# A change to a kernel

A Trainium2 kernel in raw Bass. Each change is traced through the code before it is run; then its result is given, and at the end why.

## The inputs

From the reference program:

~~~python
D_MODEL = 1024
BATCH = 1
SEQ = 512
DEPTH = 2
N_MIXERS = 2
N_A_LAYERS = (DEPTH + 1) // 2
N_B_LAYERS = DEPTH // 2
EPS = 1e-6
HG_HEADS = 6
HG_KDIM = 128
HG_VDIM = 128
HG_CHUNK = 64
HG_F = HG_HEADS * HG_KDIM
HG_V = HG_HEADS * HG_VDIM
MLA_HEADS = 6
MLA_Q_LORA = 384
MLA_KV_LORA = 256
MLA_NOPE = 128
MLA_ROPE = 64
MLA_QK = MLA_NOPE + MLA_ROPE
MLA_VDIM = 128
ROPE_THETA = 10000.0
Q_BLOCK = 128
MEM_LEN = 256
MEM_HEADS = 4
MEM_HDIM = 64
MEM_W = MEM_HEADS * MEM_HDIM
MIX_W = 768
OUT_W = MIX_W + MEM_W
HG_IN_W = 2 * HG_F + 2 * HG_V + MEM_W
MLA_IN_W = MLA_Q_LORA + MLA_KV_LORA + MLA_ROPE + MEM_W
D_FF = 2816
CONV_W = 3
DEPTH_2 = 1
CTX_LEN = 256
GRID_W = 64
W_CONV = 512
W_FNO = 512
N_FGROUPS = 4
N_HEADS = 8
HEAD_DIM = 64
W_ATTN = N_HEADS * HEAD_DIM
WIN_H = 8
WIN_W = 16
Q_BLOCK_W = 16
K_BLOCK_W = 2 * WIN_W
N_BRANCH = 3
NEG_INF = -1e30
D_IN = 4 * W_CONV + 2 * W_FNO + 4 * W_ATTN + N_BRANCH * D_MODEL
KV_LO = 4 * W_CONV + 2 * W_FNO + W_ATTN
def setup_inputs(seed=0):
    out = dict(first_inputs(seed))
    for name, value in second_inputs(seed + 1).items():
        if name != "x":
            out[name + "_2"] = value
    return out
def setup_inputs(seed=0):
    import zlib
    import numpy as np
    out = dict(_drawn_inputs(seed))
    spreads = {}
    factors = {'mix_norm_g': 3.416,
     'ffn_norm_g': 2.847,
     'mem_norm_g': 8.0,
     'mem_q_norm_g': 8.0,
     'mem_k_norm_g': 8.0,
     'conv_b': 2.941,
     'hg_lb_logits': 2.729,
     'hg_out_norm_g': 4.768,
     'mla_qa_norm_g': 8.0,
     'mla_kva_norm_g': 8.0,
     'mla_q_norm_g': 8.0,
     'mla_k_norm_g': 8.0,
     'ctx_2': 8.0,
     'c_ctx_2': 3.944,
     'norm_g_2': 5.454,
     'b_ada_2': 8.0,
     'b_in_2': 8.0,
     'b_conv_2': 64.0,
     'rpb_2': 200.0,
     'w_br_c_2': 2.769}
    for name, (base, spread) in spreads.items():
        noise = np.random.default_rng([zlib.crc32(name.encode()), seed]).standard_normal(out[name].shape)
        drawn = base * np.exp(spread * noise) if base else spread * noise
        out[name] = __import__('jax').numpy.asarray(drawn.astype(out[name].dtype))
    for name, factor in factors.items():
        out[name] = (out[name] * factor).astype(out[name].dtype)
    return out
~~~

## The kernel

This version passes the check below. Parts that the changes do not touch are left out, as marked.

~~~python
from contextlib import ExitStack
import numpy as np
import concourse.bass as bass
from concourse import mybir
from concourse.alu_op_type import AluOpType as ALU
F32, F32R, U32, I32 = mybir.dt.float32, mybir.dt.float32r, mybir.dt.uint32, mybir.dt.int32
ACT = mybir.ActivationFunctionType
AX = mybir.AxisListType.X
P, T, D, KC = 128, 512, 1024, 8
NMEM = 256
FF = 2816
FC = FF // P
# ... lines 13 to 18 left out
S_M = 0
S_Z0 = S_M + 4
S_O0 = S_Z0 + 13
S_U0 = S_O0 + 4
S_D0 = S_U0 + 22
S_Z1 = S_D0 + 16
S_UQ = S_Z1 + 4
S_UKV = S_UQ + 3
S_O1 = S_UKV + 3
S_U1 = S_O1 + 4
S_D1 = S_U1 + 22
S_QKV = S_D1 + 16
S_GC = S_QKV + 8
# ... lines 32 to 35 left out
S_F = S_BA + 2
S_GF = S_F + 4
S_BF = S_GF + 4
S_O2 = S_BF + 2
# ... lines 40 to 62 left out
class Chain:
    def __init__(self, eng, sem):
        self.eng, self.sem, self.n = eng, sem, 0
    def __call__(self, ins):
        self.n += 1
        ins.then_inc(self.sem, 1)
        self.eng.wait_ge(self.sem, self.n)
def build(nc, dr, out):
    KB = 1024
    base = 16512
    RAW, WHI, WLO, HR, XT, CONST, SCR, WORK = (base + KB * k for k in (0, 16, 32, 48, 80, 96, 106, 118))
    def at(name, off, shape, dt=F32):
# ... lines 75 to 79 left out
    hh = at("hh", HR, [P, KC, T], F32R)
    hl = at("hl", HR + 16 * KB, [P, KC, T], F32R)
# ... lines 82 to 92 left out
    def w(name, kb, shape, dt=F32):
        return at(name, WORK + int(kb * KB), shape, dt)
# ... lines 95 to 126 left out
    wq, wk, wcz, wvr = (w(n, k, [P, 4, T]) for n, k in (("wq", 0), ("wk", 8), ("wcz", 16), ("wvr", 24)))
    vtok = w("vtok", 32, [P, 8, T])
    wkc, wvc, vct = w("wkc", 48, [P, 4, NMEM]), w("wvc", 52, [P, 4, NMEM]), w("vct", 56, [P, 2, T])
    wbias = w("wbias", 60, [P, 8, 8, 48])
    wbm = w("wbm", 72, [P, 4, NMEM])
    pr2 = w("pr2", 76, [P, 3, T])
# ... lines 133 to 140 stand in the diff
    sig = w("sig", 48, [P, KC, T])
    atmp = w("atmp", 16, [P, 2, T])
    az = w("az", 20, [P, 2, T])
    acc2 = w("acc2", 24, [P, 2, T])
# ... lines 145 to 151 left out
    ps = nc.alloc_psum_tensor("ps", [P, 8, T], F32)
    def cc(name, a=0, n=None):
        return con[:, COFF[name] + a:COFF[name] + a + (n or dict(CON)[name])]
# ... lines 155 to 162 left out
    with ExitStack() as ctx:
# ... lines 164 to 166 left out
        hi_ready, lo_ready = sem("hi_ready"), sem("lo_ready")
        used = sem("used")
        emptied = sem("emptied")
        x_in, c_in, m_in = sem("x_in"), sem("c_in"), sem("m_in")
        tr, ev = sem("tr"), sem("ev")
        sq_ready, sq_added, sum_ready, rstd_ready = sem("sq_ready"), sem("sq_added"), sem("sum_ready"), sem("rstd_ready")
        msq_ready, msq_added = sem("msq_ready"), sem("msq_added")
        t_ready, thi_ready, split_done = sem("t_ready"), sem("thi_ready"), sem("split_done")
# ... lines 175 to 187 left out
        q_act, q_dve = sem("q_act"), sem("q_dve")
        ctx_in, b_in, dft_in = sem("ctx_in"), sem("b_in"), sem("dft_in")
        vt_c, vt_tr, vt_ev = sem("vt_c"), sem("vt_tr"), sem("vt_ev")
# ... lines 191 to 194 left out
        Q_MEM = 0
        Q_H0 = Q_MEM + 16
        Q_Y0 = Q_H0 + 8
        Q_F0 = Q_Y0 + 8
        Q_H1 = Q_F0 + 8
        Q_C1 = Q_H1 + 8
        Q_Y1 = Q_C1 + 5
        Q_F1 = Q_Y1 + 8
        Q_H2 = Q_F1 + 8
# ... lines 204 to 206 left out
        Q_BF = Q_BA + 4
        Q_M2 = Q_BF + 4
# ... lines 209 to 222 left out
        def _(sp):
            sp.dma_start(xtok[:], dr["x"].rearrange("a (t p) d -> p (a t) d", p=P)).then_inc(x_in, 16)
            def load(s, src):
                if s >= 2:
                    sp.wait_ge(lo_ready, s - 1)
                wd = src.shape[1]
                sp.dma_start(wraw[:, s % 2, 0:wd], src).then_inc(raw_ready[s % 2], 16)
            def load_many(s0, n, dram):
                wd = dram.shape[2]
                i0 = 0
# ... lines 233 to 235 left out
                with sp.Fori(0, (n - i0) // 2) as i:
                    for u in range(2):
                        s = s0 + i0 + u
                        src = dram[bass.ds(2 * i + (i0 + u), 1), :, :].rearrange("a p n -> (a p) n")
                        sp.wait_ge(lo_ready, 2 * i + (s - 1))
                        sp.dma_start(wraw[:, s % 2, 0:wd], src).then_inc(raw_ready[s % 2], 16)
            load_many(0, S_O0, dr["w0"])
            sp.wait_ge(used, S_O0)
            for a in range(NADA):
                if a >= 4:
                    sp.wait_ge(ada_used, a - 3)
                sp.dma_start(ada[:, a % 4, :], dr["wada"][a]).then_inc(ada_in[a % 4], 16)
# ... lines 248 to 254 left out
        def _(pe):
            mm = nc.tensor.matmul
            def three(o, wsl, asl, K, moving_w=False):
                for k in range(K):
                    for n, (a, b) in enumerate(((0, 0), (0, 1), (1, 0))):
                        l, r = (wsl(a, k), asl(b, k)) if not moving_w else (asl(b, k), wsl(a, k))
                        last = mm(o, l, r, start=(k == 0 and n == 0), stop=(k == K - 1 and n == 2))
                return last
            def wv(par, cols, width=256, off=0, n=P):
# ... lines 264 to 273 stand in the diff
                if m == 0:
                    return
                if m == 1:
                    for u in range(2):
                        s = S + i0 + u
                        pe.wait_ge(emptied, max(s - lead, S))
                        pe.wait_ge(lo_ready, s + 1)
                        body(s % 2).then_inc(used, 1)
                    return
                with pe.Fori(0, m) as i:
                    for u in range(2):
                        s = S + i0 + u
                        pe.wait_ge(emptied, 2 * i + (s - lead))
                        pe.wait_ge(lo_ready, 2 * i + (s + 1))
                        body(s % 2).then_inc(used, 1)
            def plain(par, act=None, K=8):
                a = act or hv_()
                for b in range(2):
                    last = three(ps[:, 2 * par + b, :], wv(par, 256, off=b * P), a, K)
                return last
            pe.wait_ge(c_in, 32)
            pe.wait_ge(m_in, 16)
            for n in range(4):
                if n >= 2:
                    pe.wait_ge(ev, n - 1)
                for j in range(4):
                    k, mt = 2 * n + j // 2, j % 2
                    last = nc.tensor.transpose(ps[:, 4 + n % 2, j * P:(j + 1) * P], mtok[:, mt, k * P:(k + 1) * P], cc("ident"))
                last.then_inc(tr, 1)
            pe.wait_ge(x_in, 16)
            for n in range(8):
                if n == 2:
                    pe.wait_ge(msq_added, 8)
                    mm(ps[:, 6, 0:NMEM], cc("ones"), msq[:, 2, :], start=True, stop=True).then_inc(sum_ready, 1)
                pe.wait_ge(ev, n + 3)
                for tt in range(4):
                    last = nc.tensor.transpose(ps[:, 4 + n % 2, tt * P:(tt + 1) * P], xtok[:, tt, n * P:(n + 1) * P], cc("ident"))
                last.then_inc(tr, 1)
            def norm_sum(n):
                pe.wait_ge(sq_added, 8 * n + 8)
                mm(ps[:, 7, :], cc("ones"), sqacc, start=True, stop=True).then_inc(sum_ready, 1)
            norm_sum(0)
            def mem_proj(l):
# ... lines 317 to 319 left out
                pe.wait_ge(split_done, Q_MEM + 8 * l + 8)
                pe.wait_ge(lo_ready, s + 1)
                for b in range(2):
                    last = three(ps[:, 2 * (s % 2), b * NMEM:(b + 1) * NMEM], wv(s % 2, 256, off=b * P), act, 8)
                last.then_inc(used, 1)
                s += 1
                pe.wait_ge(lo_ready, s + 1)
# ... lines 327 to 329 left out
                last.then_inc(used, 1)
# ... lines 331 to 333 left out
            def hn_sums(r, mats):
                if r >= 2:
                    pe.wait_ge(hn_rstd, r - 1)
                for j, m in enumerate(mats):
                    i = HN_AT[r] + j
                    pe.wait_ge(hn_sq, i + 1)
                    lhs, rhs = m(i)
                    mm(ps[:, 4 + r % 2, :], lhs, rhs, start=(j == 0), stop=(j == len(mats) - 1)).then_inc(hn_mm, 1)
            def whole(name):
# ... lines 343 to 350 stand in the diff
                                 lambda a, k: (hh, hl)[a][:, k, tt * P:(tt + 1) * P], 8, moving_w=True)
                return last
            slot_loop(S_Z0 + 6, 3, tok_major)
            slot_loop(S_Z0 + 9, 4, plain)
# ... lines 355 to 364 left out
            for hf in range(2):
                pe.wait_ge(g_dve, 3)
                if hf == 0:
                    pe.wait_ge(emptied, S_O0)
# ... lines 369 to 393 left out
                    last = nc.tensor.transpose(ps[:, n % 2, c * P:(c + 1) * P], hKL[:, n, c * P:(c + 1) * P], cc("ident"))
# ... lines 395 to 436 left out
                            last = nc.tensor.transpose(ps[:, b, j * P:(j + 1) * P], prs[kind][:, u % 3, j * P:(j + 1) * P], cc("ident"))
# ... lines 438 to 446 left out
            def mem_attention(l, q, kmm, vmm):
# ... lines 448 to 451 left out
                def pv(g, b):
                    for h in (2 * g, 2 * g + 1):
                        for c in range(2):
                            last = mm(ps[64 * (h % 2):64 * (h % 2) + 64, b, :], vmm[:, c, h * 64:(h + 1) * 64],
                                      pts[l][h % 2][:, c, :], start=(c == 0), stop=(c == 1))
                    return last
                prs["mem"] = (pr0, pr1)[l]
                r = (H_QM0, H_QM1)[l]
                attention("mem", (A_M0, A_M1)[l], (G_M0, G_M1)[l], scores, pv, lambda: pe.wait_ge(hn_done, r + 2))
# ... lines 461 to 472 stand in the diff
                    for n in range(2):
                        s = S_D + 2 * n
                        pe.wait_ge(emptied, 4 * i + (s - 2))
                        for hf in range(2):
                            pe.wait_ge(lo_ready, 4 * i + (s + hf + 1))
                            par = (s + hf) % 2
                            for k in range(11):
                                for m, (a, b) in enumerate(((0, 0), (0, 1), (1, 0))):
                                    last = mm(ps[:, n, :], (whi, wlo)[a][:, par, k * P:(k + 1) * P],
                                              (gh, gl)[b][:, 11 * hf + k, :],
                                              start=(hf == 0 and k == 0 and m == 0), stop=(hf == 1 and k == 10 and m == 2))
# ... lines 484 to 491 stand in the diff
            def uq(par):
                for b in range(3):
                    last = three(ps[:, b, :], wv(par, 384, off=b * P), hv_(), 3)
                return last
            slot_loop(S_UQ, 3, uq, lead=0)
            pe.wait_ge(split_done, Q_C1 + 5)
# ... lines 498 to 505 left out
            def half(h, rhs):
                r = slice(64 * (h % 2), 64 * (h % 2) + 64)
                return lambda i: (con[r, COFF["ones"]:COFF["ones"] + P], rhs[r, :])
            for h in range(HH):
                hn_sums(H_Q1 + h, [whole("ones"), half(h, sqr[:, 0, :])])
                if h % 2 == 1:
# ... lines 512 to 514 left out
                    mm(ps[:, 6, :], cc("rot"), mqr[:, h // 2, :], start=True, stop=True).then_inc(rot_mm, 1)
            pe.wait_ge(kq_ready, 1)
            pe.wait_ge(rot_rd, 3)
            mm(ps[:, 6, :], cc("rot"), z1[:, 5, :], start=True, stop=True).then_inc(rot_mm, 1)
# ... lines 519 to 530 left out
            def mla_pv(h, b):
                for i in range(4):
                    t = slice(i * P, (i + 1) * P)
                    for j in range(i + 1):
                        last = mm(ps[:, b, t], mv[:, j, h * P:(h + 1) * P], pt1[h % 2][:, j, t], start=(j == 0), stop=(j == i))
# ... lines 536 to 581 stand in the diff
                q = wq[r, h // 2, cb * P:(cb + 1) * P]
                ks = wk[r, h // 2, :].rearrange("p (r c) -> p r c", c=64)[:, :, KCS[cb]:KCS[cb] + 32]
                mm(ps[:, b, 0:256].rearrange("p (r c) -> p r c", c=32), q, ks, start=True, stop=True)
                return mm(ps[:, b, 256:512], q, wkc[r, h // 2, :], start=True, stop=True)
# ... lines 586 to 594 left out
            def win_ready():
                pe.wait_ge(vt_ev, 12)
                pe.wait_ge(emptied, S_GC)
# ... lines 598 to 600 left out
            def branch(S, q):
                pe.wait_ge(split_done, q + 4)
                for s in (S, S + 1):
                    pe.wait_ge(emptied, max(S, s - 1))
                    pe.wait_ge(lo_ready, s + 1)
                    for b in range(4):
                        last = three(ps[:, 4 * (s % 2) + b, :], wv(s % 2, 512, off=b * P),
                                     lambda a, k: (bh, bl)[a][:, k, :], 4)
                    last.then_inc(used, 1)
# ... lines 610 to 624 left out
            for g in range(4):
# ... lines 626 to 628 left out
                for tt in range(4):
                    for i in range(2):
                        last = mm(ps[:, 6 + g % 2, :], xc[:, tt, g, i * P:(i + 1) * P], dft[:, 4 * i + tt, :],
                                  start=(tt == 0 and i == 0), stop=(tt == 3 and i == 1))
# ... lines 633 to 640 stand in the diff
                tt, q = n // 2, n % 2
                if n >= 2:
                    pe.wait_ge(y_ev, n - 1)
                for i in range(4):
                    k = 4 * q + i
                    last = nc.tensor.transpose(ps[:, n % 2, i * P:(i + 1) * P], yT[:, k, tt * P:(tt + 1) * P], cc("ident"))
                last.then_inc(y_tr, 1)
        @block.gpsimd
        def _(pool):
            def lo(s, i=None):
                n = s + 1 if i is None else 2 * i + (s + 1)
                pool.wait_ge(hi_ready, n)
                nc.gpsimd.tensor_tensor(wlo[:, s % 2, :], wraw[:, s % 2, :], whi[:, s % 2, :].bitcast(F32),
                                        ALU.subtract).then_inc(lo_ready, 1)
# ... lines 655 to 672 left out
            for n in range(32):
                cb, h = n // 8, n % 8
                if n == 0:
                    pool.wait_ge(b_in, 128)
                if n >= 4:
                    pool.wait_ge(mx_ready, A_W + n - 3)
                off = (0, -8, -8, -16)[cb] + 16
# ... lines 680 to 684 left out
        def _(act):
            A = nc.scalar.activation
            link = Chain(act, ch_act)
            state = {"conv": 0, "q": 0, "ada": False}
            act.dma_start(con[:], dr["con"]).then_inc(c_in, 16)
            act.dma_start(vec[:], dr["vec"]).then_inc(c_in, 16)
            act.dma_start(mtok[:], dr["mem"].rearrange("a (t p) d -> p (a t) d", p=P)).then_inc(m_in, 16)
            nc.scalar.preload_act_table_set("natural_log_exp_and_others")
            def conv(s, i=None, step=2):
                k = 0 if i is None else i
                h = step // 2
                if s >= 2 or i is not None:
                    act.wait_ge(used, k * step + (s - 1))
                act.wait_ge(raw_ready[s % 2], k * (16 * h) + 16 * (s // 2 + 1))
                A(whi[:, s % 2, :], wraw[:, s % 2, :], ACT.Copy).then_inc(hi_ready, 1)
            def conv_upto(n):
                while state["conv"] <= min(n, NS - 1):
                    conv(state["conv"])
                    state["conv"] += 1
            def hi(dst, src=None, wd=T):
                q = state["q"]
                act.wait_ge(t_ready, q + 1)
                A(dst, (src if src is not None else tb[q % 2])[:, 0:wd], ACT.Copy).then_inc(thi_ready, 1)
                state["q"] += 1
            def squares(n, wait):
                for k in range(8):
# ... lines 711 to 714 left out
                    A(tb[k % 2], xT[:, k, :], ACT.Square).then_inc(sq_ready, 1)
            def rnorm(i, src, dst, scale, eps):
                act.wait_ge(sum_ready, i + 1)
                link(A(dst, src, ACT.Ln, bias=eps, scale=scale))
                A(dst, dst, ACT.Exp, scale=-0.5).then_inc(rstd_ready, 1)
# ... lines 720 to 722 left out
            for n in range(8):
                act.wait_ge(ev, n // 2 + 1)
                if n >= 2:
                    act.wait_ge(msq_added, n - 1)
# ... lines 727 to 744 left out
            def hn_ln(r, scale, eps):
# ... lines 746 to 749 left out
                A(rstd, rstd, ACT.Exp, scale=-0.5).then_inc(hn_rstd, 1)
# ... lines 751 to 757 left out
            act.wait_ge(emptied, S_Z0 + 3)
            A(cs, vv("cc", 0, 16), ACT.Silu).then_inc(ada_cs, 1)
            A(hq[:], hq[:], ACT.Silu).then_inc(g_act, 1)
            act.wait_ge(emptied, S_Z0 + 13)
            A(hgate[:], hgate[:], ACT.Silu).then_inc(g_act, 1)
            A(hk[:], hk[:], ACT.Sigmoid).then_inc(g_act, 1)
            nc.scalar.preload_act_table_set("natural_log_exp_and_others")
            act.wait_ge(g_dve, 1)
            A(lbx[:, 0:18], lbx[:, 0:18], ACT.Exp).then_inc(g_act, 1)
            act.wait_ge(g_dve, 2)
            A(hE[:], hb[:], ACT.Ln).then_inc(g_act, 1)
            for j in range(14):
                hf = j % 2
                act.wait_ge(lv_d, j + 1)
                A(hE[:, 3 * hf:3 * hf + 3, :], hE[:, 3 * hf:3 * hf + 3, :], ACT.Exp).then_inc(lv_e, 1)
            act.wait_ge(lv_d, 15)
            A(hE[:], hE[:], ACT.Exp).then_inc(lv_e, 1)
            act.wait_ge(st_k, 1)
            A(hE[:], hb[:], ACT.Exp).then_inc(lv_e, 1)
# ... lines 777 to 779 left out
            for n in range(HH):
                act.wait_ge(st_tr, n + 1)
                A(hkT[:, n, :, :], ps[:, n % 2, 0:3 * P].rearrange("p (c k) -> p c k", k=P), ACT.Copy).then_inc(st_tc, 1)
# ... lines 783 to 791 left out
            def attention(kind, U0, G0, prb, evac, pvbuf, chunk=None):
                us = units(kind)
                for n in range(len(us) + 4):
# ... lines 795 to 802 left out
                    if 2 <= n < len(us) + 2:
# ... lines 804 to 806 left out
                        w_ = pvbuf(m)
                        if w_:
                            act.wait_ge(pv_done, w_)
                        dst, src = evac(m, ps[:, (7, 3)[u % 2], :])
                        A(dst, src, ACT.Copy).then_inc(pt_ready, 1)
# ... lines 812 to 820 left out
            def out_proj(S, n):
                conv_upto(S + 1)
                conv_upto(S + 2)
                for j in range(4):
                    conv_upto(S + j + 1)
                    act.wait_ge(emptied, S + j + 1)
                    for k in (2 * j, 2 * j + 1):
                        i = 8 * n + k
                        act.wait_ge(sq_added, i - 1)
                        A(tb[k % 2], xT[:, k, :], ACT.Square).then_inc(sq_ready, 1)
            out_proj(S_O0, 1)
            nc.scalar.preload_act_table_set("natural_log_exp_and_others")
            rnorm(2, ps[:, 7, :], rstd, 1.0 / D, cc("e1"))
            for k in range(8):
                hi(hh[:, k, :])
# ... lines 836 to 848 stand in the diff
                            wc = cw + 88 + 22 * ab + u
                            A(scr[:, 2 * u + ab, :], ps[:, 2 * par + ab, :], ACT.Identity, bias=vec[:, bass.ds(2 * i + col, 1)],
                              scale=vec[:, bass.ds(2 * i + wc, 1)]).then_inc(f_acc, 1)
                        act.wait_ge(f_conv, 2 * i + (b0 + u + 1))
                        A(scr[:, 2 * u, :], scr[:, 2 * u, :], ACT.Silu).then_inc(f_silu, 1)
# ... lines 854 to 860 stand in the diff
                        conv_upto(S + 2 * k + j)
                    act.wait_ge(emptied, S + 2 * k + 2)
                    i = 8 * n + k
                    act.wait_ge(sq_added, i - 1)
                    A(tb[k % 2], xT[:, k, :], ACT.Square).then_inc(sq_ready, 1)
            ffn_up(S_U0, 0)
            ffn_down(S_D0, 2)
            act.wait_ge(used, S_Z1)
            act.dma_start(posi[:], bass.AP(tensor=dr["pos"].tensor, offset=0, ap=[[0, P], [1, T]])).then_inc(pos_in, 16)
# ... lines 870 to 874 left out
            for j, dst in enumerate((sinT, cosT)):
                act.wait_ge(rp_d, j + 1)
                A(dst[:], posf[:, j, :], ACT.Sin).then_inc(rp_a, 1)
# ... lines 878 to 880 left out
            hn_sq_(H_C1, [(lambda j=j: act.wait_ge(emptied, S_Z1 + j // 2 + 1), z1[:, j, :]) for j in range(3)])
            hn_sq_(H_C1 + 1, [(lambda j=j: act.wait_ge(emptied, S_Z1 + 3), z1[:, 3 + j, :]) for j in range(2)])
# ... lines 883 to 891 left out
            act.wait_ge(emptied, S_O1)
            act.wait_ge(split_done, Q_C1 + 5)
            for h in range(HH):
# ... lines 895 to 897 left out
                A(sqr[r, 0, :], mqr[r, h // 2, :], ACT.Square).then_inc(hn_sq, 1)
                hn_ln(H_Q1 + h, 1.0, cc("e192"))
            for h in range(HH):
                hn_sq_(H_K1 + h, [(None, mkn[:, h, :])])
                act.wait_ge(hn_mm, HN_AT[H_K1 + h])
                A(sqr[0:64, 1, :], posf[0:64, 0, :], ACT.Square).then_inc(hn_sq, 1)
# ... lines 904 to 916 left out
            rnorm(4, ps[:, 7, :], rstd, 1.0 / D, cc("e1"))
            for k in range(8):
                hi(hh[:, k, :])
            ffn_up(S_U1, 1)
            ffn_down(S_D1, 4)
# ... lines 922 to 963 stand in the diff
                for j in range(4):
                    conv_upto(S + j + 1)
                    act.wait_ge(emptied, S + j + 1)
                    A(sig[:, 2 * j:2 * j + 2, :], sig[:, 2 * j:2 * j + 2, :], ACT.Sigmoid).then_inc(q_act, 1)
                conv_upto(S + 5)
            gates(S_GC, 1)
            conv_upto(S_A)
            for j in range(4):
# ... lines 972 to 974 left out
                A(az[:, j % 2, :], az[:, j % 2, :], ACT.Silu).then_inc(q_act, 1)
# ... lines 976 to 981 left out
            act.dma_start(dft[:], dr["dft"].rearrange("a (t p) d -> p (a t) d", p=P)).then_inc(dft_in, 16)
            act.dma_start(dcc[:], dr["dcc"]).then_inc(dft_in, 16)
            act.wait_ge(emptied, S_F + 4)
            A(fz[:], fz[:], ACT.Silu).then_inc(q_act, 1)
# ... lines 986 to 996 left out
        def _(dve):
            V = nc.vector
            TT, TS, STT = V.tensor_tensor, V.tensor_scalar, V.scalar_tensor_tensor
            link = Chain(dve, ch_dve)
            state = {"q": 0, "pend": None}
            def flush():
                if state["pend"] is None:
                    return
                q, src, dh, dl = state["pend"]
                dve.wait_ge(thi_ready, q + 1)
                TT(dl, src, dh.bitcast(F32), ALU.subtract).then_inc(split_done, 1)
                state["pend"] = None
            def split(emit, dh, dl, src=None, wd=T):
                q = state["q"]
                t = (src if src is not None else tb[q % 2])[:, 0:wd]
                if q >= 2:
                    dve.wait_ge(split_done, q - 1)
                emit(t).then_inc(t_ready, 1)
                state["q"] += 1
                flush()
                state["pend"] = (q, t, dh, dl)
            def add_sq(n, k):
                i = 8 * n + k
                dve.wait_ge(sq_ready, i + 1)
                if k:
                    dve.wait_ge(sq_added, i)
                    TT(sqacc, sqacc, tb[k % 2], ALU.add).then_inc(sq_added, 1)
                else:
                    V.tensor_copy(sqacc, tb[k % 2]).then_inc(sq_added, 1)
                if k == 7:
                    dve.wait_ge(sq_added, i + 1)
            def add_msq(buf, n, k):
                i = 8 * n + k
                dve.wait_ge(msq_ready, i + 1)
                if k:
                    dve.wait_ge(msq_added, i)
                    TT(buf[:, 2, :], buf[:, 2, :], buf[:, k % 2, :], ALU.add).then_inc(msq_added, 1)
                else:
                    V.tensor_copy(buf[:, 2, :], buf[:, k % 2, :]).then_inc(msq_added, 1)
            for n in range(4):
                dve.wait_ge(tr, n + 1)
                V.tensor_copy(memT[:, 2 * n:2 * n + 2, :].rearrange("p a b -> p (a b)"), ps[:, 4 + n % 2, :]).then_inc(ev, 1)
            for k in range(8):
                add_msq(msq, 0, k)
            for n in range(8):
                dve.wait_ge(tr, 4 + n + 1)
                V.tensor_copy(xT[:, n, :], ps[:, 4 + n % 2, :]).then_inc(ev, 1)
# ... lines 1044 to 1059 left out
            def empty(s):
                dve.wait_ge(used, s + 1)
            def bank(s, b):
                return ps[:, 2 * (s % 2) + b, :]
# ... lines 1064 to 1070 left out
            def hn_apply(r, ops):
                dve.wait_ge(hn_rstd, r + 1)
                for n, (dst, src, g) in enumerate(ops):
                    ins = STT(out=dst, in0=src, scalar=g, in1=rstd, op0=ALU.mult, op1=ALU.mult)
# ... lines 1075 to 1132 left out
            for j in range(14):
# ... lines 1134 to 1143 left out
                def copies(j):
# ... lines 1145 to 1150 left out
                    for h3 in range(3):
                        hd = 3 * hf + h3
                        o = h3 * 256
                        for c in range(4):
                            src = ps[:, 3 * hf + o // 512, o % 512 + 64 * c:o % 512 + 64 * c + 64].rearrange("p (g t) -> p g t", t=h)
# ... lines 1156 to 1170 left out
            for n in range(HH):
                dve.wait_ge(st_kv, n + 1)
                for c in range(3):
                    kvp = ps[:, 2 + n % 2, c * P:(c + 1) * P]
                    if c == 0:
                        ins = copy(hS[:, 0, n, :], kvp)
                    else:
                        ins = STT(out=hS[:, c, n, :], in0=hS[:, c - 1, n, :], scalar=hE[:, n, c * P + P - 1:c * P + P], in1=kvp,
# ... lines 1179 to 1296 left out
            for j in range(2):
# ... lines 1298 to 1305 left out
                TS(r_, r_, 3.1415925, -3.1415925, ALU.min, ALU.max).then_inc(rp_d, 1)
# ... lines 1307 to 1311 left out
            for r, (c0, nn, g) in enumerate(((0, 3, "qa"), (3, 2, "kva"))):
# ... lines 1313 to 1317 left out
                dve.wait_ge(split_done, state["q"])
# ... lines 1319 to 1321 left out
            TS(z1[:, 5, :], z1[:, 5, :], vv("knr"), None, ALU.mult).then_inc(kq_ready, 1)
            for s in range(S_UQ, S_UKV):
# ... lines 1324 to 1327 left out
                V.tensor_copy(mqr[:, p, :], ps[:, 2, :]).then_inc(emptied, 1)
# ... lines 1329 to 1337 left out
            def rope(x, r):
                dve.wait_ge(rot_mm, r + 1)
                TT(rtmp[:, 0, :], ps[:, 6, :], sinT[:], ALU.mult).then_inc(rot_rd, 1)
# ... lines 1341 to 1367 left out
            def norm_mod(i, src, rs, K, c, dh, dl, wd):
                dve.wait_ge(rstd_ready, i)
                for k in range(8):
                    def emit(t):
                        link(STT(out=t, in0=src[:, k, :], scalar=gsc[:, 2 * k + c:2 * k + c + 1], in1=rs, op0=ALU.mult, op1=ALU.mult))
                        return TS(t, t, mod[:, 2 * k + c:2 * k + c + 1], None, ALU.add)
# ... lines 1374 to 1384 stand in the diff
            for s in (S_QKV, S_QKV + 1):
                empty(s)
                for b in range(2):
                    j = 2 * (s - S_QKV) + b
                    for cb in range(4):
                        last = TS(wq[:, j, cb * P:(cb + 1) * P].rearrange("p (r q) -> p r q", q=16),
# ... lines 1391 to 1420 stand in the diff
                y = wcz[:, hp, :].rearrange("p (r c q) -> p r c q", c=4, q=16)[:, :, cb, :]
                TT(y, ps[:, b, 0:P].rearrange("p (r q) -> p r q", q=16), y, ALU.mult).then_inc(o_read, 1)
            attention("win", A_W, G_W, pr2, win_take)
            dve.wait_ge(o_read, 16)
            for j in range(4):
                split(lambda t: copy(t, wcz[:, j, :]), bh[:, j, :], bl[:, j, :])
            flush()
            def gates(S, bb):
                for j in range(4):
                    empty(S + j)
# ... lines 1431 to 1437 stand in the diff
                    for b in range(4):
                        k = 4 * (s - S) + b
                        o = ps[:, 4 * (s % 2) + b, :]
                        if first:
                            last = TT(mm_[:, k, :], o, sig[:, k, :], ALU.mult)
# ... lines 1443 to 1449 stand in the diff
            branch(S_BC, 5, True)
            for j in range(4):
                s = S_A + 2 * j
                p_ = atmp[:, 0, :]
                empty(s)
                link(TS(atmp[:, 1, :], bank(s, 0), bcol(B_AC + j), None, ALU.add))
                STT(out=p_, in0=bank(s, 1), scalar=bcol(B_AX + j), in1=atmp[:, 1, :], op0=ALU.add, op1=ALU.mult).then_inc(emptied, 1)
# ... lines 1457 to 1463 left out
                TS(az[:, j % 2, :], bank(s + 1, 1), bcol(B_AZ + j), None, ALU.add).then_inc(emptied, 1)
                dve.wait_ge(q_act, 5 + j + 1)
# ... lines 1466 to 1469 left out
            for s in range(S_F, S_F + 4):
                j0 = s - S_F
# ... lines 1472 to 1476 left out
            for n in range(8):
                g, q = n // 2, n % 2
                dve.wait_ge(df_mm, n + 1)
                TS(xc[:, 2 * q:2 * q + 2, g, :], ps[:, 4 + n % 2, :].rearrange("p (a b) -> p a b", b=256), 1.0 / 256, None,
                   ALU.mult).then_inc(df_ev, 1)
            dve.wait_ge(q_act, 14)
            for g in range(4):
                dve.wait_ge(df_mm, 8 + g + 1)
# ... lines 1485 to 1494 stand in the diff
            for k in range(8):
                last = STT(out=yT[:, k, :], in0=xT[:, k, :], scalar=vv("fin", k), in1=rstd, op0=ALU.mult, op1=ALU.mult)
            last.then_inc(yn_ready, 1)
            for n in range(8):
                tt, q = n // 2, n % 2
                dve.wait_ge(y_tr, n + 1)
                V.tensor_copy(ytok[:, tt, q * T:(q + 1) * T], ps[:, n % 2, :]).then_inc(y_ev, 1)
def slots(wm, K, cols):
    n = wm.shape[1] // cols
    return np.ascontiguousarray(wm.reshape(K, P, n, cols).transpose(2, 1, 0, 3).reshape(n, P, K * cols))
# ... lines 1505 to 1509 left out
    return slots(np.concatenate([x, y], axis=2).reshape(-1, 2 * n * P), 8, 256)
# ... lines 1511 to 1537 left out
    return np.concatenate([c[n] for n, _ in CON], axis=1)
def layout(i):
# ... lines 1540 to 1549 left out
    uq = np.concatenate([uq[:, :, :, 0:128].reshape(384, 3, 256), uq[:, :, :, 128:192].reshape(384, 3, 128)], axis=2)
    ukv = i["mla_w_ukv"][0].reshape(256, 3, 2, 2, 128).transpose(0, 1, 3, 2, 4)
    d["w1"] = np.concatenate([slots(z, 8, 256), padded(slots(uq.reshape(384, 1152), 3, 384)),
                              padded(slots(ukv.reshape(256, 1536), 2, 512))] + out_up(1))
# ... lines 1554 to 1560 stand in the diff
    d["wada"] = slots(i["w_ada_2"][0], 8, 256)
    r = i["rpb_2"][0].transpose(1, 0, 2)
    r = np.pad(r, ((0, 0), (0, 0), (16, 17))).reshape(120, 64)
    d["rpb"] = np.stack([r[:, 15 - q:63 - q] for q in range(16)])
    twice = lambda v: np.concatenate([v, v]).reshape(P, 1)
# ... lines 1566 to 1586 left out
def kernel(**inputs):
# ... lines 1588 to 1590 left out
    arrays, dr = {}, {}
    for name, a in layout({k: np.asarray(v) for k, v in inputs.items()}).items():
        a = np.ascontiguousarray(a)
        arrays["in_" + name] = a
        dr[name] = nc.dram_tensor("in_" + name, a.shape, mybir.dt.from_np(a.dtype), kind="ExternalInput").ap()
# ... lines 1596 to 1598 left out
~~~

## The check

Each version is built for the chip and then run in the instruction-level simulator with its race detector on. The run must end, and the outputs must be finite and agree with the reference within bounds. A version can fail by a data race, a semaphore race, a deadlock, NaN or inf, wrong values, a read of memory that it has not written, or a refusal by the build. The simulator fills memory that was never written with NaN and refuses most reads of bytes that still belong to an earlier tile.

## Change 1, to the kernel above

~~~diff
--- before.py
+++ after.py
@@ -133,8 +133,8 @@
     ptw = w("ptw", 24, [P, 4, 4, P])
     vtmp = w("vtmp", 76, [P, 2, D])
     ctok = w("ctok", 76, [P, 2, D])
-    ctxT = w("ctxT", 16, [P, KC, NMEM])
-    ch, cl = w("ch", 32, [P, KC, NMEM], F32R), w("cl", 40, [P, KC, NMEM], F32R)
+    ctxT = w("ctxT", 48, [P, KC, NMEM])
+    ch, cl = w("ch", 60, [P, KC, NMEM], F32R), w("cl", 68, [P, KC, NMEM], F32R)
     csq = w("csq", 84, [P, 3, NMEM])
     bh, bl = w("bh", 0, [P, 4, T], F32R), w("bl", 8, [P, 4, T], F32R)
     mm_ = w("mm_", 32, [P, KC, T])
@@ -264,10 +264,26 @@
                 return lambda a, k: (whi, wlo)[a][:, par, k * cols + off:k * cols + off + n]
             def hv_(k0=0):
                 return lambda a, k: (hh, hl)[a][:, k0 + k, :]
-            def slot_loop(S, n, body, lead=1):
+            def first_slot(S, q):
+                pe.wait_ge(lo_ready, S + 1)
+                for k in range(8):
+                    pe.wait_ge(split_done, q + k + 1)
+                    for b in range(2):
+                        o, w_ = ps[:, 2 * (S % 2) + b, :], wv(S % 2, 256, off=b * P)
+                        mm(o, w_(0, k), hh[:, k, :], start=(k == 0), stop=False)
+                        mm(o, w_(0, k), hl[:, k, :], start=False, stop=False)
+                        last = mm(o, w_(1, k), hh[:, k, :], start=False, stop=(k == 7))
+                last.then_inc(used, 1)
+            def slot_loop(S, n, body, lead=1, q=None):
                 pe.wait_ge(emptied, S)
                 i0 = n % 2
-                if i0:
+                if q is not None:
+                    first_slot(S, q)
+                    if not i0:
+                        pe.wait_ge(lo_ready, S + 2)
+                        body((S + 1) % 2).then_inc(used, 1)
+                        i0 = 2
+                elif i0:
                     pe.wait_ge(lo_ready, S + 1)
                     body(S % 2).then_inc(used, 1)
                 m = (n - i0) // 2
@@ -343,8 +359,7 @@
                 return lambda i: (cc(name), sqbuf(i))
             for l in range(2):
                 hn_sums(H_KM + l, [whole("b64")])
-            pe.wait_ge(split_done, Q_H0 + 8)
-            slot_loop(S_Z0, 6, plain)
+            slot_loop(S_Z0, 6, plain, q=Q_H0)
             def tok_major(par):
                 for tt in range(4):
                     last = three(ps[:, 2 * par + tt // 2, (tt % 2) * 256:(tt % 2) * 256 + 256], wv(par, 256, n=256),
@@ -461,12 +476,10 @@
             pts = [pt0, pt1]
             pe.wait_ge(mod_ready, 1)
             mem_attention(0, qm0, km0, vm0)
-            pe.wait_ge(split_done, Q_Y0 + 8)
-            slot_loop(S_O0, 4, plain)
+            slot_loop(S_O0, 4, plain, q=Q_Y0)
             norm_sum(1)
             def ffn(S_U, S_D, q, layer):
-                pe.wait_ge(split_done, q + 8)
-                slot_loop(S_U, 22, plain)
+                slot_loop(S_U, 22, plain, q=q)
                 pe.wait_ge(f_lo, 22 * layer + 22)
                 pe.wait_ge(emptied, S_D)
                 with pe.Fori(0, 4) as i:
@@ -484,8 +497,7 @@
                             last.then_inc(used, 1)
             ffn(S_U0, S_D0, Q_F0, 0)
             norm_sum(2)
-            pe.wait_ge(split_done, Q_H1 + 8)
-            slot_loop(S_Z1, 4, plain)
+            slot_loop(S_Z1, 4, plain, q=Q_H1)
             hn_sums(H_C1, [whole("ones")] * 3)
             hn_sums(H_C1 + 1, [whole("ones")] * 2)
             pe.wait_ge(split_done, Q_C1 + 3)
@@ -536,46 +548,53 @@
                 return last
             attention("mla", A_MLA, G_MLA, mla_scores, mla_pv, lambda: pe.wait_ge(hn_done, H_QM1 + 2))
             mem_attention(1, z1[:, 6:8, :], km1, vm1)
-            pe.wait_ge(split_done, Q_Y1 + 8)
-            slot_loop(S_O1, 4, plain)
+            slot_loop(S_O1, 4, plain, q=Q_Y1)
             norm_sum(3)
             ffn(S_U1, S_D1, Q_F1, 1)
             norm_sum(4)
-            pe.wait_ge(ctx_in, 16)
-            for n in range(4):
+            def ctx_tr(n):
                 if n >= 2:
                     pe.wait_ge(ev, 12 + n - 1)
                 for j in range(4):
                     k, mt = 2 * n + j // 2, j % 2
                     last = nc.tensor.transpose(ps[:, 4 + n % 2, j * P:(j + 1) * P], ctok[:, mt, k * P:(k + 1) * P], cc("ident"))
                 last.then_inc(tr, 1)
-            pe.wait_ge(split_done, Q_H2 + 8)
-            slot_loop(S_QKV, 2, plain)
+            pe.wait_ge(ctx_in, 16)
+            ctx_tr(0)
+            ctx_tr(1)
+            slot_loop(S_QKV, 2, plain, q=Q_H2)
+            ctx_tr(2)
+            ctx_tr(3)
+            pe.wait_ge(lo_ready, S_QKV + 3)
+            pe.wait_ge(emptied, S_QKV + 1)
+            plain(S_QKV % 2).then_inc(used, 1)
             pe.wait_ge(msq_added, 16)
             mm(ps[:, 6, 0:NMEM], cc("ones"), csq[:, 2, :], start=True, stop=True).then_inc(sum_ready, 1)
+            pe.wait_ge(lo_ready, S_QKV + 4)
+            pe.wait_ge(emptied, S_QKV + 2)
+            plain((S_QKV + 1) % 2).then_inc(used, 1)
             pe.wait_ge(split_done, Q_CTX + 8)
             def kv(par):
                 for b in range(2):
                     three(ps[:, 4 + par, b * NMEM:(b + 1) * NMEM], wv(par, 256, off=b * P),
                           lambda a, k: (ch, cl)[a][:, k, :], 8)
                 return plain(par)
-            slot_loop(S_QKV + 2, 4, kv)
-            pe.wait_ge(emptied, S_QKV + 6)
-            for j in range(4):
-                pe.wait_ge(vt_c, j + 1)
-                for q in range(2):
-                    n = 3 * j + q
-                    if n >= 3:
-                        pe.wait_ge(vt_ev, n - 2)
-                    for i in range(4):
-                        last = nc.tensor.transpose(ps[:, 4 + q, i * P:(i + 1) * P], vtmp[:, j % 2, (4 * q + i) * P:(4 * q + i + 1) * P], cc("ident"))
-                    last.then_inc(vt_tr, 1)
-                if j >= 1:
-                    pe.wait_ge(vt_ev, 3 * j)
-                for i in range(2):
-                    last = nc.tensor.transpose(ps[:, 6, i * P:(i + 1) * P], wvc[:, j, i * P:(i + 1) * P], cc("ident"))
-                last.then_inc(vt_tr, 1)
-            slot_loop(S_QKV + 6, 2, plain)
+            slot_loop(S_QKV + 4, 2, kv)
+            for u in range(2):
+                s = S_QKV + 6 + u
+                pe.wait_ge(emptied, s - 1)
+                pe.wait_ge(lo_ready, s + 1)
+                kv(s % 2).then_inc(used, 1)
+                for j in (2 * u, 2 * u + 1):
+                    pe.wait_ge(vt_c, j + 1)
+                    for q in range(3):
+                        n = 3 * j + q
+                        if n >= 2:
+                            pe.wait_ge(vt_ev, n - 1)
+                        for i in range(4 if q < 2 else 2):
+                            src = vtmp[:, j % 2, (4 * q + i) * P:(4 * q + i + 1) * P] if q < 2 else wvc[:, j, i * P:(i + 1) * P]
+                            last = nc.tensor.transpose(ps[:, 6 + n % 2, i * P:(i + 1) * P], src, cc("ident"))
+                        last.then_inc(vt_tr, 1)
             def win_scores(n, b):
                 cb, h = n // 8, n % 8
                 r = slice(64 * (h % 2), 64 * (h % 2) + 64)
@@ -633,8 +652,7 @@
                 last.then_inc(df_mm, 1)
             slot_loop(S_GF, 4, plain)
             branch(S_BF, Q_BF)
-            pe.wait_ge(split_done, Q_M2 + 8)
-            slot_loop(S_O2, 4, plain)
+            slot_loop(S_O2, 4, plain, q=Q_M2)
             norm_sum(5)
             pe.wait_ge(yn_ready, 1)
             for n in range(8):
@@ -836,13 +854,12 @@
             def ffn_up(S, layer):
                 cw, cb = VOFF[f"cw{layer}"], VOFF[f"cb{layer}"]
                 b0 = 22 * layer
-                assert state["conv"] == S + 1
+                conv_upto(S + 1)
                 with act.Fori(0, 11) as i:
                     for u in range(2):
                         s = S + u
                         par = s % 2
-                        conv(s + 1, i)
-                        act.wait_ge(used, 2 * i + (s + 1))
+                        conv(s + 2, i)
                         act.wait_ge(f_lo, 2 * i + b0)
                         for ab in range(2):
                             col = cb + 22 * ab + u
@@ -854,7 +871,7 @@
                         act.wait_ge(f_g, 2 * i + (b0 + u + 1))
                         A(gh[:].rearrange("p c t -> p (c t)")[:, bass.ds((2 * i + u) * T, T)], scr[:, 2 * u, :],
                           ACT.Copy).then_inc(f_hi, 1)
-                state["conv"] = S + 23
+                state["conv"] = S + 24
             def ffn_down(S, n):
                 for k in range(8):
                     for j in (1, 2):
@@ -922,42 +939,45 @@
             nc.scalar.preload_act_table_set("natural_log_exp_and_others")
             act.wait_ge(used, S_QKV)
             act.dma_start(ctok[:], dr["ctx"].rearrange("a (t p) d -> p (a t) d", p=P)).then_inc(ctx_in, 16)
-            for r in range(8):
-                act.dma_start(wbias[r * 16:r * 16 + 16, :, :, :].rearrange("p a b c -> p (a b) c"),
-                              dr["rpb"][:, (7 - r) * 8:(7 - r) * 8 + 64, :]).then_inc(b_in, 16)
             rnorm(5, ps[:, 7, :], rstd, 1.0 / D, cc("e1"))
             for k in range(8):
                 hi(hh[:, k, :])
-            for n in range(8):
-                act.wait_ge(ev, 12 + n // 2 + 1)
-                act.wait_ge(msq_added, 8 + n - 1)
-                A(csq[:, n % 2, :], ctxT[:, n, :], ACT.Square).then_inc(msq_ready, 1)
+            def ctx_squares(half):
+                for n in range(4 * half, 4 * half + 4):
+                    act.wait_ge(ev, 12 + n // 2 + 1)
+                    act.wait_ge(msq_added, 8 + n - 1)
+                    A(csq[:, n % 2, :], ctxT[:, n, :], ACT.Square).then_inc(msq_ready, 1)
             conv_upto(S_QKV + 1)
+            ctx_squares(0)
             conv_upto(S_QKV + 2)
+            conv_upto(S_QKV + 3)
+            ctx_squares(1)
+            conv_upto(S_QKV + 4)
             rnorm(6, ps[:, 6, 0:NMEM], csq[:, 2, :], 1.0 / D, cc("e1"))
             for k in range(8):
                 hi(ch[:, k, :], wd=NMEM)
-            for s in range(S_QKV + 3, S_QKV + 7):
+            for s in range(S_QKV + 5, S_QKV + 8):
                 conv_upto(s)
+            act.wait_ge(emptied, S_QKV + 6)
             for j in range(4):
-                act.wait_ge(emptied, S_QKV + 6)
                 if j >= 2:
+                    conv_upto(S_QKV + 8)
                     act.wait_ge(vt_tr, 3 * (j - 2) + 2)
                 for cb in range(4):
                     src = wvr[:, j, :].rearrange("p (r c) -> p r c", c=64)[:, :, KCS[cb]:KCS[cb] + 32]
                     last = A(vtmp[:, j % 2, cb * 256:(cb + 1) * 256].rearrange("p (r c) -> p r c", c=32), src, ACT.Copy)
                 last.then_inc(vt_c, 1)
-            conv_upto(S_QKV + 7)
-            conv_upto(S_QKV + 8)
-            act.wait_ge(emptied, S_QKV + 8)
+            act.wait_ge(used, S_QKV + 8)
+            for r in range(8):
+                act.dma_start(wbias[r * 16:r * 16 + 16, :, :, :].rearrange("p a b c -> p (a b) c"),
+                              dr["rpb"][:, (7 - r) * 8:(7 - r) * 8 + 64, :]).then_inc(b_in, 16)
             A(wcz[:], wcz[:], ACT.Silu).then_inc(q_act, 1)
             nc.scalar.preload_act_table_set("natural_log_exp_and_others")
-            conv_upto(S_GC)
+            conv_upto(S_GC + 1)
             act.wait_ge(vt_ev, 12)
             def win_evac(m, b):
                 return ptw[:, (A_W + m) % 4, :, :], b.rearrange("p (c t) -> p c t", t=P)
             attention("win", A_W, G_W, pr2, win_evac, lambda m: G_W + m // 2 - 1 if m >= 4 else G_W)
-            conv_upto(S_GC + 1)
             for j in range(4):
                 hi(bh[:, j, :])
             def gates(S, n0):
@@ -1374,11 +1394,13 @@
                     split(emit, dh[:, k, :], dl[:, k, :], wd=wd)
                 flush()
             norm_mod(6, xT, rstd, 8, 0, hh, hl, T)
-            for n in range(4):
-                dve.wait_ge(tr, 12 + n + 1)
-                V.tensor_copy(ctxT[:, 2 * n:2 * n + 2, :].rearrange("p a b -> p (a b)"), ps[:, 4 + n % 2, :]).then_inc(ev, 1)
-            for k in range(8):
-                add_msq(csq, 1, k)
+            def ctx_in_half(half):
+                for n in (2 * half, 2 * half + 1):
+                    dve.wait_ge(tr, 12 + n + 1)
+                    V.tensor_copy(ctxT[:, 2 * n:2 * n + 2, :].rearrange("p a b -> p (a b)"), ps[:, 4 + n % 2, :]).then_inc(ev, 1)
+                for k in range(4 * half, 4 * half + 4):
+                    add_msq(csq, 1, k)
+            ctx_in_half(0)
             def bcol(n):
                 return vv("bin", n)
             B_AX, B_AB, B_AC, B_AZ, B_FU, B_FZ, B_Q, B_K, B_V, B_CZ, B_GA, B_GF, B_GC = 0, 4, 8, 12, 16, 20, 24, 28, 32, 36, 40, 48, 56
@@ -1391,30 +1413,36 @@
                                   bank(s, b).rearrange("p (r c q) -> p r c q", c=4, q=16)[:, :, cb, :],
                                   bcol(B_Q + j), 0.125, ALU.add, ALU.mult)
                 last.then_inc(emptied, 1)
+            ctx_in_half(1)
+            def take_cz(u):
+                s = S_QKV + 2 + u
+                empty(s)
+                for b in range(2):
+                    last = TS(wcz[:, 2 * u + b, :], bank(s, b), bcol(B_CZ + 2 * u + b), None, ALU.add)
+                last.then_inc(emptied, 1)
+            take_cz(0)
             norm_mod(7, ctxT, csq[:, 2, :], 8, 1, ch, cl, NMEM)
-            for s in range(S_QKV + 2, S_QKV + 6):
-                j0 = s - S_QKV - 2
+            take_cz(1)
+            def take_kv(s, lat, cxt, bb):
                 empty(s)
-                lat, cxt, bb = (wk, wkc, B_K) if j0 < 2 else (wvr, wvc, B_V)
                 for b in range(2):
-                    j = 2 * (j0 % 2) + b
+                    j = 2 * ((s - S_QKV) % 2) + b
                     TS(lat[:, j, :], bank(s, b), bcol(bb + j), None, ALU.add)
                     last = TS(cxt[:, j, :], ps[:, 4 + s % 2, b * NMEM:(b + 1) * NMEM], bcol(bb + j), None, ALU.add)
                 last.then_inc(emptied, 1)
-            for j in range(4):
-                for q in range(3):
-                    dve.wait_ge(vt_tr, 3 * j + q + 1)
-                    if q < 2:
-                        last = V.tensor_copy(vtok[:, 4 * q:4 * q + 4, j * P:(j + 1) * P], ps[:, 4 + q, :].rearrange("p (a b) -> p a b", b=P))
-                    else:
-                        last = V.tensor_copy(vct[:, :, j * P:(j + 1) * P], ps[:, 6, 0:256].rearrange("p (a b) -> p a b", b=P))
-                    last.then_inc(vt_ev, 1)
-            for s in (S_QKV + 6, S_QKV + 7):
-                empty(s)
-                for b in range(2):
-                    j = 2 * (s - S_QKV - 6) + b
-                    last = TS(wcz[:, j, :], bank(s, b), bcol(B_CZ + j), None, ALU.add)
-                last.then_inc(emptied, 1)
+            take_kv(S_QKV + 4, wvr, wvc, B_V)
+            take_kv(S_QKV + 5, wvr, wvc, B_V)
+            for u in range(2):
+                take_kv(S_QKV + 6 + u, wk, wkc, B_K)
+                for j in (2 * u, 2 * u + 1):
+                    for q in range(3):
+                        n = 3 * j + q
+                        dve.wait_ge(vt_tr, n + 1)
+                        if q < 2:
+                            last = V.tensor_copy(vtok[:, 4 * q:4 * q + 4, j * P:(j + 1) * P], ps[:, 6 + n % 2, :].rearrange("p (a b) -> p a b", b=P))
+                        else:
+                            last = V.tensor_copy(vct[:, :, j * P:(j + 1) * P], ps[:, 6 + n % 2, 0:256].rearrange("p (a b) -> p a b", b=P))
+                        last.then_inc(vt_ev, 1)
             dve.wait_ge(q_act, 1)
             def win_take(g, b):
                 cb, hp = g // 4, g % 4
@@ -1431,7 +1459,7 @@
                     for b in range(2):
                         last = TS(sig[:, 2 * j + b, :], bank(S + j, b), bcol(bb + 2 * j + b), None, ALU.add)
                     last.then_inc(emptied, 1)
-            def branch(S, n, first, add=True):
+            def branch(S, n, first):
                 dve.wait_ge(q_act, n)
                 for s in (S, S + 1):
                     empty(s)
@@ -1443,7 +1471,7 @@
                         else:
                             last = TT(sig[:, k, :], o, sig[:, k, :], ALU.mult)
                     last.then_inc(emptied, 1)
-                if not first and add:
+                if not first:
                     dve.wait_ge(emptied, S + 2)
                     link(TT(mm_[:], mm_[:], sig[:], ALU.add))
             gates(S_GC, B_GC)
@@ -1485,10 +1513,18 @@
                 split(lambda t: TT(t, ps[:, 6 + g % 2, :], fz[:, g, :], ALU.mult), bh[:, g, :], bl[:, g, :])
             flush()
             gates(S_GF, B_GF)
-            branch(S_BF, 18, False, add=False)
-            dve.wait_ge(emptied, S_BF + 2)
-            for k in range(8):
-                split(lambda t: TT(t, mm_[:, k, :], sig[:, k, :], ALU.add), hh[:, k, :], hl[:, k, :])
+            dve.wait_ge(q_act, 18)
+            for s in (S_BF, S_BF + 1):
+                empty(s)
+                for b in range(4):
+                    k = 4 * (s - S_BF) + b
+                    ins = TT(sig[:, k, :], ps[:, 4 * (s % 2) + b, :], sig[:, k, :], ALU.mult)
+                    if b == 3:
+                        ins.then_inc(emptied, 1)
+                        dve.wait_ge(emptied, s + 1)
+                    else:
+                        link(ins)
+                    split(lambda t: TT(t, mm_[:, k, :], sig[:, k, :], ALU.add), hh[:, k, :], hl[:, k, :])
             flush()
             out_proj(S_O2, 5, gate=lambda k: mod[:, 32 + 2 * k:33 + 2 * k])
             dve.wait_ge(rstd_ready, 8)
@@ -1554,7 +1590,7 @@
     w2 = i["w_in_2"][0]
     br = lambda n: slots(i[n][0], 4, 512)
     conv = np.stack([paired(w2, 1024, 0, 4), paired(w2, 512, 1536, 4)], axis=1).reshape(8, P, SLOT)
-    d["w2"] = np.concatenate([slots(w2[:, 3072:5120], 8, 256), slots(w2[:, 7168:8192], 8, 256), br("w_br_c_2"),
+    d["w2"] = np.concatenate([*(slots(w2[:, a:a + 512], 8, 256) for a in (3072, 4608, 4096, 3584)), slots(w2[:, 7168:8192], 8, 256), br("w_br_c_2"),
                               conv, slots(w2[:, 5120:6144], 8, 256), br("w_br_a_2"),
                               slots(w2[:, 2048:3072], 8, 256), slots(w2[:, 6144:7168], 8, 256), br("w_br_f_2"),
                               slots(i["w_out_2"][0], 8, 256)])
~~~

### Trace

1. Hunks, in diff order.
 - Buffers: `ctxT` moves to WORK 48-56 KB, `ch` to 60-68, `cl` to 68-76.
 - PE `first_slot` and `slot_loop(..., q=)`: banks 2*(S%2)+b; semaphores `split_done`, `lo_ready`, `used`.
 - Callers at S_Z0, S_O0, S_U, S_Z1, S_O1, S_QKV, S_O2 lose their wait for all eight splits.
 - PE QKV part: `ctx_tr` in halves, slots reordered q, cz, v, k; V transposes use banks 6 and 7.
 - ACT `ffn_up`: converts slot s+2 instead of s+1.
 - ACT QKV: squares in halves, `wbias` DMA later, conv order changed.
 - DVE: `ctx_in_half`, `take_cz`, `take_kv`; `branch` loses `add`; the BF branch is fused with its splits.
 - Host: `w2` column order.

2. Slot constants. S_Z0=4, S_O0=17, S_U0=21, S_D0=43, S_Z1=59, S_UQ=63, S_O1=69, S_U1=73, S_D1=95, S_QKV=111, S_GC=119.

3. `slot_loop` trips. With n=22, the first slot and S+1 are peeled, i0=2, m=10; the Fori covers S+2 to S+21. At i=0, u=0 it waits `emptied` S+1, which is slot S, one slot beyond... Correction: count S+1 means slots up to S are empty, and slot S+2 reuses slot S's banks, so it is exact. n=6 gives m=2; n=4 gives m=1 with `max(s - lead, S)`; n=2 gives m=0 and `return`. S+1 has no new `emptied` wait, but its banks were last slot S-1's, covered by `pe.wait_ge(emptied, S)`.

4. `first_slot` arithmetic. Per k it issues hi·hh, hi·hl, lo·hh, the three products of `three`. The two b groups are open together, but in different banks, so by the Trainium skill's PSUM page (`first_mm` clears one 2 KiB bank) neither start clears the other. Stop is on k=7. The PE completes matmuls in program order, so `used` on the last covers all.

5. Does `split_done` q+k+1 prove `hh[:, k]` and `hl[:, k]`? `flush` waits `thi_ready` q+1, then writes `dl` and increments, so both are written. In `norm_mod` k ascends. For Y0 and Y1 the emission order stands in lines left out; nothing printed contradicts mixer heads 0 to 5 then memory 6, 7, which is also PE's order (`mem_attention` last).

6. Could the first slot at S_O0 or S_O1 (odd, banks 2 and 3) overwrite an attention bank still unread, now that only split 1 is awaited? Bank 3 holds transposed probabilities read by ACT before `pt_ready`, which the later value matmuls need. The value-matmul banks are in lines left out. This stays the one open risk; the later slot S+1 is safe, since k=7 awaits all eight splits.

7. `ffn_up`. `conv_upto(S + 1)` is after the eight `hi` calls and waits `used` ≥ S. In the loop `conv(s + 2, i)` waits `used` ≥ 2i+s+1, the removed wait exactly, so the banks of slot s are complete before ACT reads them. i=0, u=0: slot S+2 after slot S. i=10, u=1: slot S+23 after S+21. Then `state["conv"] = S + 24`, and `ffn_down` goes on at S_D+2. `used` for a slot implies its `lo_ready`, so Pool no longer reads the overwritten `whi`. Cycle? PE slot s needs `emptied` s-1, meaning slot s-2, whose ACT work was issued earlier. None appears.

8. Memory. `ctxT` 48-56 covers `wkc` and `wvc`. DVE writes `wvc` in `take_kv(S_QKV + 4)`, after `norm_mod(7)` whose reads of `ctxT` are linked; ACT's squares ended before `rnorm(6)`. `ch`/`cl` 60-76 cover `wbias` 60-72 and `wbm` 72-76. The `wbias` DMA waits `used` ≥ S_QKV+8, the last `kv`; Pool's mask work waits `b_in` 128. `vtok` 32-48 and `vct` 56-60 touch neither new place. `wcz` 16-24 may now be written early because `ctxT` left it. `ctok` 76-84 meets `vtmp`, written after `emptied` S_QKV+6. Old FFN data is dead: ACT waits `used` S_QKV before the `ctok` DMA, which leads to `tr` and every writer here.

9. QKV deadlock check.
 - PE: ctx_tr 0 and 1 (banks 4, 5), slots 111 and 112. ACT: `rnorm(5)`, eight `hi`, conv 112, squares 0-3. DVE: splits, copies at `tr` 13 and 14, four adds, q evacuation.
 - ctx_tr(2) awaits `ev` 13, ctx_tr(3) `ev` 14, both from half 0. Slot 113 awaits `emptied` 112 and `lo_ready` 114; conv 113 needs `used` 112.
 - ACT squares 4-7 follow conv 114, which needs `used` 113, slot 112. DVE half 1 needs `tr` 15 and 16. `msq_added` reaches 16; PE sums into bank 6.
 - conv 115 needs `used` 114, slot 113, issued before the sum. `rnorm(6)`, the CTX splits, then `take_cz(1)`: slot 114 needs `emptied` 113 only.
No wait points backwards.

10. K and V. `slot_loop(115, 2, kv)` waits `emptied` 115. PE slot 117 waits `emptied` 116 and slot 118 `emptied` 117, the same-bank predecessors in both 2*par and 4+par. ACT fills `vtmp` 0 and 1 after `emptied` 117, before needing slot 117. For j=2 conv 119 needs `used` 118, slot 117, and `vt_tr` ≥ 2 frees buffer 0; for j=3 `vt_tr` ≥ 5 frees buffer 1.

11. Transposes: n=0 bank 6, n=1 bank 7, n=2 waits `vt_ev` 1, n=11 waits `vt_ev` 10. Bank 6 and bank 7 sums were read by ACT before the CTX splits. DVE evacuates j=0,1 after `take_kv(117)` and j=2,3 after `take_kv(118)`, matching PE's issue order. `vt_ev` ends at 12, as awaited.

12. Is the host order consistent? Starts 3072, 4608, 4096, 3584 give q, cz, v, k, two slots each. `j = 2 * ((s - S_QKV) % 2) + b` gives 0-3 for both v and k, and `take_cz(u)` uses B_CZ+2u+b. Consistent.

13. Silu of `wcz` lost `emptied` S_QKV+8; its data are complete at `emptied` 115, and ACT waited 117. `conv_upto(S_GC + 1)` needs `used` 119, just met.

14. BF branch. The sig product is linked, or for b=3 awaited through `emptied` s+1, before the add reads it, the semaphore the Trainium skill's VectorE page demands. `hh` is rewritten after `used` S_BF+1; the gate matmuls that read `hh` come earlier on the PE. Of its `emptied` waits PE needs only `emptied` S_BF for both BF slots, on separate four-bank sets, but the second slot also waits for its `lo_ready`, so ACT's `t_ready` waits could starve it if ACT converts that slot only after its `hi` calls; those lines are left out. S_O2 itself waits `emptied` S_O2.

15. Weighing. No printed line yields a race, cycle or wrong index. The riskiest new printed access is the `wbias` DMA over `ch`/`cl`, closed by `act.wait_ge(used, S_QKV + 8)`. The remaining doubt is step 6, a bank race at S_O0 or S_O1, and split order there. The forecast is a pass.

Verdict before the run: it passes the check (chance of passing: 75 in 100).

### Result

The version passed the check.

## Why change 1 passed

A near version read memory that it had not written, or went out of bounds:

~~~text
RuntimeError: Attempt to read data for sbuf tensor ch_121 (id: 78) accessed memory that's potentially conflicting with
  - vtok_110 (line 75, 
~~~

From that version to this one:

~~~diff
--- before.py
+++ after.py
@@ -135,5 +135,5 @@
     ctok = w("ctok", 76, [P, 2, D])
     ctxT = w("ctxT", 48, [P, KC, NMEM])
-    ch, cl = w("ch", 32, [P, KC, NMEM], F32R), w("cl", 40, [P, KC, NMEM], F32R)
+    ch, cl = w("ch", 60, [P, KC, NMEM], F32R), w("cl", 68, [P, KC, NMEM], F32R)
     csq = w("csq", 84, [P, 3, NMEM])
     bh, bl = w("bh", 0, [P, 4, T], F32R), w("bl", 8, [P, 4, T], F32R)
@@ -940,7 +940,4 @@
             act.wait_ge(used, S_QKV)
             act.dma_start(ctok[:], dr["ctx"].rearrange("a (t p) d -> p (a t) d", p=P)).then_inc(ctx_in, 16)
-            for r in range(8):
-                act.dma_start(wbias[r * 16:r * 16 + 16, :, :, :].rearrange("p a b c -> p (a b) c"),
-                              dr["rpb"][:, (7 - r) * 8:(7 - r) * 8 + 64, :]).then_inc(b_in, 16)
             rnorm(5, ps[:, 7, :], rstd, 1.0 / D, cc("e1"))
             for k in range(8):
@@ -971,4 +968,8 @@
                     last = A(vtmp[:, j % 2, cb * 256:(cb + 1) * 256].rearrange("p (r c) -> p r c", c=32), src, ACT.Copy)
                 last.then_inc(vt_c, 1)
+            act.wait_ge(used, S_QKV + 8)
+            for r in range(8):
+                act.dma_start(wbias[r * 16:r * 16 + 16, :, :, :].rearrange("p a b c -> p (a b) c"),
+                              dr["rpb"][:, (7 - r) * 8:(7 - r) * 8 + 64, :]).then_inc(b_in, 16)
             A(wcz[:], wcz[:], ACT.Silu).then_inc(q_act, 1)
             nc.scalar.preload_act_table_set("natural_log_exp_and_others")
~~~

The pass turns on where `ch` and `cl` live. `kv` for S_QKV+7 (slot 118) still reads both, after the transposes for j = 0 and 1. Each transpose from n = 2 waits `pe.wait_ge(vt_ev, n - 1)`, so by n = 5 the evacuations for n = 0 to 3 have finished, and those for n = 0, 1 and 3 write `vtok`.

In the near version `ch` (32 to 40 KB) and `cl` (40 to 48 KB) lie inside `vtok` (32 to 48 KB). `vtok` chunks 0 to 3 occupy all of `ch`, so slot 118 certainly reads overwritten activations. The message names that pair: a read of `ch` conflicting with `vtok`.

The unchanged kernel used the same place safely, because every transpose came after the last `kv` in PE order, behind `pe.wait_ge(emptied, S_QKV + 6)`.

The passing version moves the pair to 60 to 76 KB, onto `wbias` (60 to 72) and `wbm` (72 to 76). `act.wait_ge(used, S_QKV + 8)` therefore holds the `wbias` DMA until slot 118 has read its operands, and Pool's loop waits `b_in` 128. The code and the message decide: a buffer may be reused only after its last reader.

The trace in hindsight. The forecast was right. Step 8 decided it: it places `ch`/`cl` clear of `vtok` 32-48 and closes the `wbias` overlap with `used` ≥ S_QKV+8. Step 11 gives the order that makes the place matter: the evacuations for j = 0 and 1 belong between slots 117 and 118.

Step 9 has two slips. "slot 114 needs `emptied` 113 only" is false: `pe.wait_ge(lo_ready, S_QKV + 4)` also requires `lo_ready` 115. "four adds" is one `tensor_copy` (k = 0) and three additions. Neither alters the conclusion. Step 3's "its banks were last slot S-1's" is false at S_O0: the printed `hKL` transposes write banks 0 and 1 after slot 16, so `emptied` S alone does not cover slot 18 there. Step 6 gives the better reason, that k=7 awaits all eight splits.

Steps 5, 6, 8 (dead FFN data) and 14 rest partly on left-out lines. The pass settles step 6's bank doubt and step 14's starvation doubt for the simulator; on a chip both are not run.

To carry over. When transposes or evacuations are interleaved into a projection loop, recompute byte ranges of every buffer they write against operands that later trips still read. When an operand is moved, delay the new neighbour's writer until the last such read.
